# A change to a kernel

A Trainium2 kernel in raw Bass. Each change is traced through the code before it is run; then its result is given, and at the end why.

## The inputs

From the reference program:

~~~python
D_MODEL = 1024
BATCH = 1
SEQ = 256
DEPTH = 1
MIX_WIDTH = D_MODEL
DN_HEADS = 4
DN_HEAD_DIM = MIX_WIDTH // 2 // DN_HEADS
DN_WIDTH = DN_HEADS * DN_HEAD_DIM
CONV_WIDTH = 4
CHUNK = 64
POOL_WINDOWS = (2, 4, 8, 16)
POOL_GROUPS = len(POOL_WINDOWS)
POOL_WIDTH = MIX_WIDTH - DN_WIDTH
POOL_GROUP_DIM = POOL_WIDTH // POOL_GROUPS
IN_WIDTH = 4 * DN_WIDTH + 2 * DN_HEADS + POOL_WIDTH
PEER_HEADS = 8
N_KEYS = 128
N_EXPERTS = N_KEYS * N_KEYS
PEER_QUERY_DIM = 256
PEER_HALF = PEER_QUERY_DIM // 2
PEER_TOPK = 16
PEER_TOKEN_BLOCK = 128
EPS = 1e-6
PLE_DIM = 256
MOBA_HEADS = 8
MOBA_HEAD_DIM = D_MODEL // 16
MOBA_WIDTH = MOBA_HEADS * MOBA_HEAD_DIM
MOBA_BLOCK = 256
MOBA_TOPK = 3
MOBA_Q_CHUNK = 64
RET_HEADS = 4
RET_HEAD_DIM = D_MODEL // 8
RET_WIDTH = RET_HEADS * RET_HEAD_DIM
RET_CHUNK = 256
MIX_WIDTH_2 = MOBA_WIDTH + RET_WIDTH
IN_PROJ_WIDTH = 3 * MOBA_WIDTH + 4 * RET_WIDTH
SEQ_PAD_MULTIPLE = 256
D_FF = 2816
CONV_WIDTH_2 = 3
RMS_EPS = 1e-6
GN_EPS = 1e-5
def setup_inputs(seed=0):
    out = dict(first_inputs(seed))
    for name, value in second_inputs(seed + 1).items():
        if name != "x":
            out[name + "_2"] = value
    return out
def setup_inputs(seed=0):
    import zlib
    import numpy as np
    out = dict(_drawn_inputs(seed))
    spreads = {}
    factors = {'dn_norm_w': 3.133,
     'attn_norm_2': 3.216,
     'ret_norm_2': 7.194,
     'ffn_norm_2': 11.895,
     'conv_b_2': 31.267,
     'ple_norm_2': 200.0,
     'final_norm_2': 23.887,
     'p_2': 8.0,
     'w_ple_2': 8.0,
     'w_ple_gate_2': 8.0}
    for name, (base, spread) in spreads.items():
        noise = np.random.default_rng([zlib.crc32(name.encode()), seed]).standard_normal(out[name].shape)
        drawn = base * np.exp(spread * noise) if base else spread * noise
        out[name] = __import__('jax').numpy.asarray(drawn.astype(out[name].dtype))
    for name, factor in factors.items():
        out[name] = (out[name] * factor).astype(out[name].dtype)
    return out
~~~

## The kernel

This version passes the check below. Parts that the changes do not touch are left out, as marked.

~~~python
import concourse.bass as bass
from concourse import mybir
from contextlib import ExitStack
import numpy as np
F32 = mybir.dt.float32
F32R = mybir.dt.float32r
BF16 = mybir.dt.bfloat16
U32 = mybir.dt.uint32
ALU = mybir.AluOpType
ACT = mybir.ActivationFunctionType
AX = mybir.AxisListType
P = 128
T = 256
TB = T // P
D = 1024
KT = D // P
TW = KT * P
DH = 4
NI = TB * DH
PG = 4
NH = 8
TOPK = 16
NEG = -3.0e38
# ... lines 24 to 31 stand in the diff
N_PROJ1 = 20
W_OUT1 = W_PROJ1 + N_PROJ1
W_QUERY = W_OUT1 + KT
N_QUERY = 2 * NH
W_EXP = W_QUERY + N_QUERY
N_EXP = P
W_UP = W_EXP + N_EXP
W_V2 = W_UP + N_EXP
# ... lines 40 to 49 left out
LEAD = 3
assert N_TILES % 4 == 0
CV = {}
_c = 0
for _n, _w in (("norm_mix", KT), ("conv", 48), ("dn_norm", 1), ("pool_scale", PG), ("norm_ffn", KT), ("norm_mid", KT),
               ("attn_norm", KT), ("ret_norm", RH), ("ffn_norm", KT), ("conv2", 3 * FF), ("conv2_b", FF),
               ("ple_norm", KT), ("final_norm", KT)):
    CV[_n] = _c
    _c += _w
N_CV = _c
SEMS = """ba_row ba_sb gw_hi gw_lo scale_ok sq_sum x_got r_norm rt_ps ident_in norm_r norm_bc qk_rn
qk_bc o_rn o_bc k_used tt_ok attn_ready x_in vec_in c1_in gate_w_in row_in wpool_in keys_in c2_in ple_in
out_done dve_step ones_ready w_hi w_lo w_used raw0 raw1 x_sq ssq norm_ms norm_sqrt norm_h src_hi operand
# ... lines 63 to 69 stand in the diff
    ctx = ExitStack()
    with ctx:
        s = {n: ctx.enter_context(nc.semaphore("s_" + n)) for n in SEMS}
        top = [-(-nc.sbuf_base // 32) * 32]
        slab = ctx.enter_context(nc.sbuf_tensor("slab", [P, (nc.sbuf_bytes_remaining - 64) // 4], F32))
        def place(name, shape, dt=F32, at=None):
            size = int(np.prod(shape)) * (2 if dt == BF16 else 4)
            size = -(-size // 32) * 32
            if at is None:
                at, top[0] = top[0], top[0] + size
            else:
                at[0], at = at[0] + size, at[0]
            return nc.alloc_sbuf_tensor_at(name, [P] + list(shape), dt, offset=at)
# ... lines 83 to 87 left out
        ident = place("ident", [P])
        ones = place("ones", [P])
        vec = place("vec", [N_CV])
        warm = place("warm", [8])
        small = top[0]
        x = place("x", [KT, T])
        pf = place("pf", [2, T])
        aux_end = top[0]
        phi = place("phi", [2, T], F32R)
        plo = place("plo", [2, T], F32R)
        aux = [small]
# ... lines 99 to 119 stand in the diff
        assert end <= nc.sbuf_usable_end, end
        a = [arena]
        h32 = place("h32", [KT, T], at=a)
        sq = place("sq", [KT, T], at=a)
        rstd = place("rstd", [TB], at=a)
        rms = place("rms", [TB], at=a)
        common = a[0]
        cst = place("cst", [11 * P + PG * T], at=a)
# ... lines 128 to 131 left out
        invc = cst[:, 10 * P:10 * P + PG * T].rearrange("p (g t) -> p g t", g=PG)
        CU = cst[:, 10 * P + PG * T:]
        gw = place("gw", [KT, 8], at=a)
        row = place("row", [8], at=a)
        wp = place("wp", [PG, P], at=a)
# ... lines 137 to 143 left out
        pp = place("pp", [PG, PAD + T], at=a)
        pa = place("pa", [PG, PAD + T], at=a)
# ... lines 146 to 152 left out
        X = place("X", I8, at=a)
# ... lines 154 to 216 left out
        def bank(b0, n, base=0):
            return flat[:, b0 * 512 + base:b0 * 512 + base + n]
        def vcol(name, j=0):
            return vec[:, CV[name] + j:CV[name] + j + 1]
        def b3(ap, n):
            return ap.unsqueeze(2).to_broadcast([P, ap.shape[1], n])
        def m3(ap, n):
            return ap.unsqueeze(1).to_broadcast([P, n, ap.shape[1]])
# ... lines 225 to 228 left out
        def _(sp):
# ... lines 230 to 234 left out
            with sp.Fori(1, N_TILES // 4) as i:
                for p in range(2):
                    sp.wait_ge(s["w_hi"], i * 4 + (2 * p - 2))
                    sp.wait_ge(s["w_lo"], i * 4 + (2 * p - 2))
                    sp.dma_start(raw[:, p, :], wts[bass.ds(i * 2 + p, 1), :, :].rearrange("a p n -> p (a n)"))\
# ... lines 240 to 245 left out
        def _(pl):
            pl.dma_start(ident[:, :], c1[:, 11 * P + PG * T:12 * P + PG * T]).then_inc(s["ident_in"], 16)
            pl.dma_start(gw[:, :, :], gate_w).then_inc(s["gate_w_in"], 16)
            pl.dma_start(row[:, :], rows.partition_broadcast(P)).then_inc(s["row_in"], 16)
            pl.dma_start(cst[:, :], c1[:, 0:11 * P + PG * T]).then_inc(s["c1_in"], 16)
            pl.dma_start(wp[:, :, :], w_pool).then_inc(s["wpool_in"], 16)
            blank = pf[:, :, :].rearrange("p a t -> p (a t)")
            nc.gpsimd.memset(blank, 0.0).then_inc(s["zero_ok"], 1)
            pl.wait_ge(s["zero_ok"], 1)
            rows_ = dense.rearrange("(p a b) o -> p a (b o)", p=P, b=2 * T)
            n_rows = rows_.shape[1] // 4
            for part in range(4):
                pl.wait_ge(s["evac"], 4 * part + 2)
                pl.dma_start(rows_[:, part * n_rows:(part + 1) * n_rows, :], m3(blank, n_rows)).then_inc(s["zeroed"], 16)
            pl.wait_ge(s["operand"], 8)
# ... lines 261 to 267 stand in the diff
                if h:
                    pl.wait_ge(s["scat"], 16 * TB * TOPK * h)
                for tb in range(TB):
                    for k in range(TOPK):
                        pl.indirect_dma_start(
                            out=dense, out_offset=bass.IndirectOffsetOnAxis(ap=spot[:, tb, h, k:k + 1], axis=0),
# ... lines 274 to 284 stand in the diff
        def split_hi(act, u, j, quad=None):
            if quad is None:
                if u >= N_TILES:
                    return
                act.wait_ge((s["raw0"], s["raw1"])[j // 2], 16 * (u // 4 + 1))
                if u >= RING:
                    act.wait_ge(s["w_used"], u - RING + 1)
            else:
                act.wait_ge((s["raw0"], s["raw1"])[j // 2], quad * 16 + 16)
                act.wait_ge(s["w_used"], quad * 4 + (j - RING + 1))
            nc.scalar.activation(whi[:, j, :], raw_tile(j // 2, j % 2), ACT.Copy).then_inc(s["w_hi"], 1)
        def split_lo(dve, u, j, quad=None):
            if quad is None:
                if u >= N_TILES:
                    return
                dve.wait_ge(s["w_hi"], u + 1)
                if u >= RING:
                    dve.wait_ge(s["w_used"], u - RING + 1)
            else:
                dve.wait_ge(s["w_hi"], quad * 4 + (j + 1))
                dve.wait_ge(s["w_used"], quad * 4 + (j - RING + 1))
            nc.vector.tensor_tensor(wlo[:, j, :], raw_tile(j // 2, j % 2), whi[:, j, :].bitcast(F32),
                                    ALU.subtract).then_inc(s["w_lo"], 1)
        def products(out_ap, wh, wl, xh, xl, first, last):
            nc.tensor.matmul(out_ap, wh, xh, start=first, stop=False, skip_group_check=True)
# ... lines 310 to 313 left out
        def gemm_tile(pe, j, dst, content=None):
# ... lines 315 to 319 left out
            m.then_inc(s["w_used"], 1)
# ... lines 321 to 346 left out
        def norm_act(act, i, first=0):
# ... lines 348 to 361 left out
        def square_add(dve, ch, i, q):
            dve.wait_ge(s["x_sq"], 4 * i + q + 1)
            ch(nc.vector.tensor_tensor(pair(sq, 0), pair(sq, 0), pair(sq, q), ALU.add))
            if q == 3:
                nc.vector.tensor_tensor(sq[:, 0, :], sq[:, 0, :], sq[:, 1, :], ALU.add).then_inc(s["sq_sum"], 1)
# ... lines 367 to 386 left out
        def norm_dve(dve, ch, i, first=1):
# ... lines 388 to 399 left out
            nc.vector.tensor_scalar(rms[:, :], bank(2, TB), 1.0 / D, EPS, ALU.mult, ALU.add).then_inc(s["norm_ms"], 1)
# ... lines 401 to 422 left out
        def operand_act(act, n, src, q):
            if n in NORM_OP:
                act.wait_ge(s["norm_h"], 4 * NORM_OP.index(n) + q + 1)
            if n:
                act.wait_ge(s["w_used"], USED_BEFORE[n])
            nc.scalar.activation(pair(ahi, q), pair(src, q), ACT.Copy).then_inc(s["src_hi"], 1)
# ... lines 429 to 437 left out
        def _(pe):
            tm = nc.tensor.matmul
            norm_pe(pe, 0)
            for u in range(N_PROJ1):
                pe.wait_ge(s["w_lo"], u + 1)
# ... lines 443 to 558 left out
            for h in range(DH):
                o = bank(6, P, base=h * T + P)
                tm(o, S1[:, h, :], qd[:, h, :], start=True, stop=False)
                tm(o, Wv[:, DH + h, :], attnT[:, DH + h, :], start=False, stop=True).then_inc(s["o_ps"], 1)
# ... lines 563 to 576 left out
            for n in range(KT):
                pe.wait_ge(s["w_lo"], W_OUT1 + n + 1)
# ... lines 579 to 597 left out
            for j in range(4):
                pe.wait_ge(s["w_lo"], W_QUERY + j + 1)
# ... lines 600 to 606 left out
            with pe.Fori(1, N_QUERY // 4) as i:
                for j in range(4):
                    pe.wait_ge(s["w_lo"], i * 4 + (W_QUERY + j + 1))
# ... lines 610 to 613 left out
                    scores((j - 1) % 4, kk[:, bass.ds(i * 4 + (j - 1), 1), :].rearrange("p a n -> p (a n)"))
            pe.wait_ge(s["evac"], W_EXP)
            pe.wait_ge(s["scores"], N_QUERY - 2)
            scores(3, kk[:, N_QUERY - 1, :])
            def hidden(j, r):
                gemm_tile(pe, j, bank(r, T))
            for n in range(4):
                pe.wait_ge(s["w_lo"], W_EXP + n + 1)
# ... lines 622 to 632 stand in the diff
                m.then_inc(s["w_used"], 1)
            with pe.Fori(0, N_EXP // 4) as i:
                for n in range(4):
                    pe.wait_ge(s["w_lo"], i * 4 + (W_UP + n + 1))
                    pe.wait_ge(s["p_split"], i * 4 + (n + 1))
                    add_outer(n, phi[:, n % 2, :], plo[:, n % 2, :])
            pe.wait_ge(s["gelu"], N_EXP)
            for k in range(KT):
                u = W_V2 + k
                pe.wait_ge(s["w_lo"], u + 1)
# ... lines 643 to 645 left out
                for tb in range(TB):
                    for half in range(2):
                        m = products(bank(2 * tb + half, 512), ahi[:, k, tb * P:(tb + 1) * P],
                                     alo[:, k, tb * P:(tb + 1) * P], whi[:, j, half * 512:(half + 1) * 512],
                                     wlo[:, j, half * 512:(half + 1) * 512], k == 0, k == KT - 1)
                m.then_inc(s["w_used"], 1)
# ... lines 652 to 656 left out
            for n in range(N_QK2):
                pe.wait_ge(s["w_lo"], W_QK2 + n + 1)
# ... lines 659 to 667 left out
            def att_scores(h):
                r0, jt = MD * (h % 2), h // 2
                rows_ = slice(r0, r0 + MD)
                if h >= 2:
                    pe.wait_ge(s["s_max"], h - 1)
                tm(bank(2 + h % 2, P), qk2[rows_, jt, 0:P], qk2[rows_, 4 + jt, 0:P], start=True, stop=True)
                tm(bank(2 + h % 2, T, base=P), qk2[rows_, jt, P:T], qk2[rows_, 4 + jt, 0:T], start=True, stop=True)\
                    .then_inc(s["s_ps"], 1)
# ... lines 676 to 683 left out
            def att_out(h):
# ... lines 685 to 692 left out
                tm(o[:, P:T], vh(1), pT[:, h % 2, 2 * P:3 * P], start=False, stop=True).then_inc(s["ao_ps"], 1)
            def ret_scores(r):
                pe.wait_ge(s["evac2"], N_QK2 + 8)
                pe.wait_ge(s["s_max"], MH)
# ... lines 697 to 702 left out
            for n in range(N_RET2):
                if n + 1 < MH:
                    att_scores(n + 1)
                pe.wait_ge(s["w_lo"], W_RET2 + n + 1)
# ... lines 707 to 715 left out
            for r in range(RH):
# ... lines 717 to 721 left out
                tm(o(1), rS[:, r, T:T + P], vr(1), start=False, stop=True).then_inc(s["ro_ps"], 1)
# ... lines 723 to 725 left out
            for k in range(KT):
                pe.wait_ge(s["w_lo"], W_OUT2 + k + 1)
# ... lines 728 to 736 left out
            for f in range(FF):
                u = W_FF + (3 * f - 1 if f else 0)
                v = f % 2
                for n in range(2):
                    pe.wait_ge(s["w_lo"], u + n + 1)
# ... lines 742 to 746 left out
                if f:
                    pe.wait_ge(s["w_lo"], u + 3)
                    pe.wait_ge(s["ff_split"], f)
                    add_outer((u + 2) % 4, phi[:, (f - 1) % 2, :], plo[:, (f - 1) % 2, :])
            pe.wait_ge(s["w_lo"], W_PLE)
            pe.wait_ge(s["ff_split"], FF)
            add_outer((W_PLE - 1) % 4, phi[:, (FF - 1) % 2, :], plo[:, (FF - 1) % 2, :])
            def embedding(i):
                pe.wait_ge(s["w_lo"], W_PLE + i + 1)
# ... lines 756 to 759 left out
                m.then_inc(s["w_used"], 1)
# ... lines 761 to 766 left out
            for n in range(KT):
                u = W_PLEG + n
                pe.wait_ge(s["w_lo"], u + 1)
# ... lines 770 to 774 left out
        def _(act):
# ... lines 776 to 779 left out
            def hi_for(u):
                split_hi(act, u + LEAD, (u + LEAD) % 4)
            act.wait_ge(s["gate_w_in"], 16)
            A(gw_hi[:, :, :], gw[:, :, :], ACT.Copy).then_inc(s["gw_hi"], 1)
            for u in range(N_PROJ1):
                hi_for(u)
                act.wait_ge(s["w_used"], u + 1)
                if u < 12:
                    A(qkv[:, u, :], bank(u % 2, T), ACT.Copy, scale=vcol("conv", 3 * 12 + u))
                    A(qraw[:, u, 3:], bank(u % 2, T), ACT.Copy).then_inc(s["evac"], 1)
                elif u < 16:
                    A(zs[:, u - 12, :], bank(u % 2, T), ACT.Silu).then_inc(s["evac"], 1)
                else:
                    A(pp[:, u - 16, PAD:], bank(u % 2, T), ACT.Copy).then_inc(s["evac"], 1)
                if u == 3:
# ... lines 795 to 800 left out
                    A(col["ea"], row[:, 4:8], ACT.Exp).then_inc(s["gate_ea"], 1)
# ... lines 802 to 810 left out
                if u == 8:
# ... lines 812 to 816 left out
                    A(col["kd"], X[:, 0:DH, P - 1:P].rearrange("p h n -> p (h n)"), ACT.Exp).then_inc(s["gexp"], 1)
# ... lines 818 to 823 left out
                if u == 18:
                    act.wait_ge(s["AnT"], 1)
                    A(AnT[:, :, :], i4(4), ACT.Copy).then_inc(s["AnT_sb"], 1)
            for l in range(1, 7):
                for c in range(TB):
                    act.wait_ge(s["U"], 2 * l - 1 + c)
                    A(of(Us, c), of(i4(2), c), ACT.Copy).then_inc(s["U_sb"], 1)
            act.wait_ge(s["w_ps"], 1)
            A(of(Wv, 0), of(i4(2), 0), ACT.Copy).then_inc(s["w_sb"], 1)
            act.wait_ge(s["kcd_ps"], 1)
            A(kcdT[:, :, :], i4(4)[:, 0:DH, :], ACT.Copy).then_inc(s["kcd_sb"], 1)
            act.wait_ge(s["w_ps"], 2)
            A(of(Wv, 1), of(i4(2), 1), ACT.Copy).then_inc(s["w_sb"], 1)
            act.wait_ge(s["s1_ps"], 1)
            A(S1[:, :, :], i4(5)[:, 0:DH, :], ACT.Copy).then_inc(s["s1_sb"], 1)
# ... lines 839 to 860 left out
            for j in range(4):
                hi_for(W_QUERY + j)
                act.wait_ge(s["w_used"], W_QUERY + j + 1)
                A(qs[:, j, :], bank(j % 2, T), ACT.Copy).then_inc(s["evac"], 1)
                if j:
                    act.wait_ge(s["sc_ps"], j)
                    A(sc[:, :, j - 1, :], bank(2 + (j - 1) % 2, T).rearrange("p (b n) -> p b n", b=TB), ACT.Copy)\
                        .then_inc(s["scores"], 1)
            with act.Fori(1, N_QUERY // 4) as i:
                for j in range(4):
                    split_hi(act, None, (j + LEAD) % 4, i + (W_QUERY // 4 + (1 if j + LEAD >= 4 else 0)))
                    act.wait_ge(s["w_used"], i * 4 + (W_QUERY + j + 1))
                    act.wait_ge(s["sc_ps"], i * 4 + (j - 3))
                    A(qs[:, j, :], bank(j % 2, T), ACT.Copy).then_inc(s["evac"], 1)
                    act.wait_ge(s["sc_ps"], i * 4 + j)
                    A(sc[:, :, bass.ds(i * 4 + (j - 1), 1), :].rearrange("p b a n -> p b (a n)"),
                      bank(2 + (j - 1) % 2, T).rearrange("p (b n) -> p b n", b=TB), ACT.Copy).then_inc(s["scores"], 1)
            act.wait_ge(s["sc_ps"], N_QUERY)
            A(sc[:, :, N_QUERY - 1, :], bank(3, T).rearrange("p (b n) -> p b n", b=TB), ACT.Copy).then_inc(s["scores"], 1)
            row_of = lambda e: ea[:, e, :] if isinstance(e, int) else \
                ea[:, bass.ds(e, 1), :].rearrange("p a t -> p (a t)")
            def gelu(n, quad=None):
                u = W_EXP + n + LEAD
                if quad is None:
                    split_hi(act, u, u % 4)
                    act.wait_ge(s["w_used"], W_EXP + n + 1)
                    A(row_of(n), bank(n % 2, T), ACT.Gelu).then_inc(s["gelu"], 1)
                else:
# ... lines 889 to 925 stand in the diff
                squares(act, 2, q)
            hi_for(W_V2)
            A(warm[:, 2:3], ones[:, 0:1], ACT.Sqrt)
            for u in range(W_V2 + 1, W_V2 + 4):
                hi_for(u)
            norm_root(act, 2)
            hi_for(W_V2 + 4)
            for q in range(4):
                squares(act, 3, q)
            for u in range(W_V2 + 5, W_QK2):
                hi_for(u)
            norm_root(act, 3)
            hi_for(W_QK2)
            hi_for(W_QK2 + 1)
            act.wait_ge(s["w_used"], W_QK2)
            act.wait_ge(s["scale_ok"], 1)
            for b0 in range(4):
                m = A(vv[:, b0 // 2, (b0 % 2) * 512:(b0 % 2 + 1) * 512], bank(b0, 512), ACT.Copy,
                      scale=r_col[:, 0, b0 // 2:b0 // 2 + 1])
            m.then_inc(s["v_sb"], 1)
            for u in range(W_QK2 + 2, W_RET2):
                hi_for(u)
            def att_pt(h):
# ... lines 949 to 951 left out
                A(pT[:, h % 2, :], bank(4 + h % 2, 3 * P), ACT.Copy).then_inc(s["pt_sb"], 1)
            def att_exp(h):
                act.wait_ge(s["s_max"], h + 1)
# ... lines 955 to 958 left out
                A(pr[:, h % 2, P:3 * P], sS[:, h % 2, P:3 * P], ACT.Exp, bias=mx[:, h, 3:4], scale=MD ** -0.5,
                  accum_out=sums[:, h, 1:2]).then_inc(s["s_exp"], 1)
# ... lines 961 to 988 left out
            for f in range(FF):
# ... lines 990 to 999 left out
                if f >= 2:
                    act.wait_ge(s["w_used"], W_FF + 3 * (f - 1) + 2)
                A(phi[:, f % 2, :], pf[:, f % 2, :], ACT.Copy).then_inc(s["ff_hi"], 1)
                if f == 2:
                    act.wait_ge(s["ple_in"], 16)
                    A(pthi[:, :, :], pt[:, :, :], ACT.Copy).then_inc(s["ple_hi"], 1)
# ... lines 1006 to 1009 left out
            for n in range(KT):
                hi_for(W_PLEG + n)
                act.wait_ge(s["w_used"], W_PLEG + n + 1)
# ... lines 1013 to 1017 left out
        def _(dve):
# ... lines 1019 to 1026 left out
            def lo_for(u):
                split_lo(dve, u + LEAD, (u + LEAD) % 4)
# ... lines 1029 to 1031 left out
            V.tensor_tensor(gw_lo[:, :, :], gw[:, :, :], gw_hi[:, :, :].bitcast(F32), ALU.subtract).then_inc(s["gw_lo"], 1)
            for n in range(N_PROJ1):
                lo_for(n)
                if n < 12:
# ... lines 1036 to 1039 left out
                    V.scalar_tensor_tensor(qkv[:, n, :], qraw[:, n, 0:T], vcol("conv", n), qkv[:, n, :],
                                           ALU.mult, ALU.add).then_inc(s["conv_done"], 1)
                if n == 1:
                    dve.wait_ge(s["ba_row"], 1)
                    V.tensor_copy(ba[0:8, :], bank(3, T, base=T)[0:8, :]).then_inc(s["ba_sb"], 1)
# ... lines 1045 to 1052 left out
                if n == 4:
# ... lines 1054 to 1057 left out
                    V.tensor_copy(gbc[:, :, :], b3(col["g"], P)).then_inc(s["g_ready"], 1)
# ... lines 1059 to 1097 left out
                if n == 17:
                    dve.wait_ge(s["kvt"], 1)
                    V.tensor_tensor(kdec[:, :, :], i4(2)[:, 0:DH, :], b3(col["kd"], P), ALU.mult)
                    V.tensor_tensor(kbg[:, :, :], i4(2)[:, DH:NI, :], b3(col["bg"], P), ALU.mult).then_inc(s["k_used"], 1)
                if n == 19:
                    dve.wait_ge(s["AnT_sb"], 1)
                    V.tensor_tensor(AmT[1][:, :, :], AnT[:, :, :], m3(LMT[1], NI), ALU.mult).then_inc(s["amt"], 2)
                    ch(V.tensor_tensor(TT[:, :, :], AnT[:, :, :], m3(LMT[0], NI), ALU.mult))
                    V.tensor_tensor(TT[:, :, :], TT[:, :, :], m3(ident[:, :], NI), ALU.add).then_inc(s["tt_ok"], 2)
                    dve.wait_ge(s["kvt"], 2)
                    V.tensor_tensor(vb[:, :, :], i4(6), b3(col["beta"], P), ALU.mult).then_inc(s["kv_ready"], 1)
# ... lines 1109 to 1112 left out
            for l in range(1, 7):
                for c in range(TB):
                    dve.wait_ge(s["Tp"], 2 * l - 1 + c)
                    if l < 6:
                        V.tensor_tensor(of(Tm, c), of(Tm, c), of(i4(4), c), ALU.add).then_inc(s["amt"], 1)
                    V.tensor_tensor(of(TT, c), of(TT, c), of(i4(6), c), ALU.add).then_inc(s["tt_ok"], 1)
# ... lines 1119 to 1131 left out
                if l == 5:
                    V.tensor_tensor(pa[:, :, PAD:], pa[:, :, PAD:], pp[:, :, PAD:], ALU.subtract).then_inc(s["pooled"], 1)
            dve.wait_ge(s["vn_ps"], 1)
            dve.wait_ge(s["w_sb"], 2)
            V.tensor_tensor(of(Wv, 1), of(Wv, 1), i4(4)[:, 0:DH, :], ALU.subtract).then_inc(s["vn_sb"], 1)
# ... lines 1137 to 1139 left out
            V.tensor_scalar(col["o_ms"], bank(2, NI), 1.0 / P, EPS, ALU.mult, ALU.add).then_inc(s["o_ms"], 1)
# ... lines 1141 to 1151 left out
            for n in range(KT):
                u = W_OUT1 + n
                lo_for(u)
                dve.wait_ge(s["w_used"], u + 1)
                V.tensor_tensor(x[:, n, :], x[:, n, :], bank(n % 2, T), ALU.add).then_inc(s["evac"], 1)
# ... lines 1157 to 1161 left out
            def next_tile(n=1):
                for _ in range(n):
                    lo_for(at[0])
                    at[0] += 1
# ... lines 1166 to 1184 left out
            over_k = lambda ap: ap.unsqueeze(3).to_broadcast([P, TB, TOPK, TOPK])
            over_j = lambda ap: ap.unsqueeze(2).to_broadcast([P, TB, TOPK, TOPK])
            eq3 = eq[:, :, :, :].rearrange("p b k j -> p (b k) j")
            cand4 = cand[:, :, :].rearrange("p b (k j) -> p b k j", k=TOPK)
            def candidates(h):
                dve.wait_ge(s["scores"], 2 * h + 2)
                top16(lambda k: v16[:, k[0], k[1], :], lambda k: i16[:, k[0], k[1], :],
                      lambda k: sc[:, k[0], 2 * h + k[1], :], [(tb, c) for tb in range(TB) for c in range(2)], 0.28)
                ch(V.tensor_tensor(cand4, over_k(v16[:, :, 0, :]), over_j(v16[:, :, 1, :]), ALU.add))
                spend(0.7)
            def choose(h):
                best = cv[:, h % 2, :, :]
# ... lines 1197 to 1203 stand in the diff
                V.tensor_scalar(cj[:, 0, :, :], ci[:, :, :], 4, None, ALU.logical_shift_right)
                ch(V.tensor_scalar(cj[:, 1, :, :], ci[:, :, :], 15, None, ALU.bitwise_and))
                ch(V.tensor_copy(cf[:, :, :, :], cj[:, :, :, :]))
# ... lines 1207 to 1226 stand in the diff
                ch(V.reciprocal(gsum[:, 2, :], gsum[:, 1, :]))
                V.tensor_tensor(gate[:, :, h, :], soft, b3(gsum[:, 2, :], TOPK), ALU.mult).then_inc(s["pick"], 1)
                spend(0.5)
            dve.wait_ge(s["seeded"], 1)
            for h in range(NH):
                candidates(h)
                if h:
# ... lines 1234 to 1288 stand in the diff
            for q in range(4):
                for k in (2 * q, 2 * q + 1):
                    m = V.tensor_scalar(h32[:, k, :], bank(4, T, base=k * T), wm[:, k:k + 1], None, ALU.mult)
                m.then_inc(s["norm_h"], 1)
                if q:
                    operand_dve(dve, 3, h32, q - 1)
            operand_dve(dve, 3, h32, 3)
            lo_for(W_V2)
# ... lines 1297 to 1300 left out
            for u in range(W_V2 + 1, W_V2 + 4):
                lo_for(u)
            def norm_inverse(i):
                dve.wait_ge(s["ssq"], i + 1)
                V.tensor_scalar(rms[:, :], bank(6, TB), 1.0 / D, EPS, ALU.mult, ALU.add).then_inc(s["norm_ms"], 1)
# ... lines 1306 to 1310 left out
            lo_for(W_V2 + 4)
# ... lines 1312 to 1328 left out
            def scaled(u, b0, dst):
                dve.wait_ge(s["w_used"], u + 1)
# ... lines 1331 to 1337 left out
            def att_norm(h):
                dve.wait_ge(s["s_exp"], h + 1)
# ... lines 1340 to 1346 left out
            def att_bias(h):
                dve.wait_ge(s["s_ps"], h + 1)
                if h >= 2:
                    dve.wait_ge(s["s_exp"], h - 1)
# ... lines 1351 to 1354 left out
                V.tensor_scalar(mx[:, h, 2:4], mx[:, h, 0:2], -(MD ** -0.5), None, ALU.mult).then_inc(s["s_max"], 1)
# ... lines 1356 to 1371 left out
            for p in range(2):
# ... lines 1373 to 1377 left out
                V.tensor_tensor(of4(ro), o, b3(rst[:, 0, 4 * p:4 * p + 4], P), ALU.subtract).then_inc(s["rxc"], 1)
# ... lines 1379 to 1381 left out
            V.tensor_scalar(rst[:, 1, :], rst[:, 1, :], 1.0 / P, 1e-5, ALU.mult, ALU.add).then_inc(s["r_ms"], 1)
# ... lines 1383 to 1385 left out
            V.tensor_tensor(ro[:, :, :], ro[:, :, :], b3(rst[:, 2, :], P), ALU.mult).then_inc(s["r_norm"], 1)
# ... lines 1387 to 1399 left out
            for f in range(FF):
# ... lines 1401 to 1403 left out
                dve.wait_ge(s["w_used"], u + 1)
# ... lines 1405 to 1410 left out
                V.scalar_tensor_tensor(fu[:, v, 2:T], up[:, 0:T - 2], vcol("conv2", f), fu[:, v, 2:T],
                                       ALU.mult, ALU.add).then_inc(s["ff_conv"], 1)
                lo_for(u + 1)
                dve.wait_ge(s["w_used"], u + 2)
# ... lines 1415 to 1431 left out
            for n in range(KT):
# ... lines 1433 to 1435 left out
                V.tensor_tensor(x[:, n, :], x[:, n, :], gs[:, n, :], ALU.add).then_inc(s["ple_add"], 1)
# ... lines 1437 to 1439 left out
def columns(w):
    n = w.shape[1] // P
    return np.ascontiguousarray(w.reshape(KT, P, n, P).transpose(2, 1, 0, 3)).reshape(n, P, TW)
def rows_of(w):
    return w.reshape(-1, P, TW)
def interleaved(first, second, third=None):
    last = third if third is not None else second
    head = [first] if third is None else [first, second]
    out = []
    for e in range(len(first) + 1):
        if e < len(first):
            out += [h[e] for h in head]
        if e:
            out.append(last[e - 1])
    return np.stack(out)
def pack(v):
    return np.ascontiguousarray(v.reshape(-1, P).T)
def constants():
    i = np.arange(P)
    low = np.float32(-1e30)
    blk = lambda l: ((i[:, None] >> (l + 1)) == (i[None, :] >> (l + 1))) & (((i[:, None] >> l) & 1) == 1) \
        & (((i[None, :] >> l) & 1) == 0)
    c1 = [i[:, None] <= i[None, :], np.where(i[:, None] > i[None, :], 0, low), blk(0)] + [blk(l).T for l in range(7)]
# ... lines 1463 to 1469 stand in the diff
        log_g = np.log(1.0 - 2.0 ** (-5.0 - r))
        d = np.where(q >= k, np.exp(log_g * np.maximum(q - k, 0)), 0.0) * P ** -0.5
        ret += [d[0:P, :], d[P:, P:]]
    dist = np.where(q <= k, (q - k).astype(np.float64), -1e30)
    c2 = np.concatenate(ret + [dist[0:P, 0:P], dist[P:, :]], axis=1).astype(np.float32)
    return c1, c2
def kernel(**a):
    import concourse.bacc as bacc
    from concourse.bass_utils import run_bass_kernel_spmd as run
    a = {k: np.asarray(v) for k, v in a.items()}
    w_in, w_in2 = a["w_in"][0], a["w_in_2"][0]
    c1, c2 = constants()
    m, r = 512, 512
    k_first = lambda w: np.concatenate([w[..., 512:1024], w[..., 0:512], w[..., 1024:]], axis=-1)
    tiles = [
        columns(k_first(w_in[:, 0:4 * 512])), columns(w_in[:, 4 * 512 + 8:]),
        columns(a["w_out"][0]), columns(a["w_query"][0]),
        np.ascontiguousarray(a["expert_down"][0].reshape(N_EXP, P, KT, P).transpose(0, 3, 2, 1)).reshape(N_EXP, P, TW),
        rows_of(a["expert_up"][0]),
        rows_of(np.concatenate([w_in2[:, 2 * m:3 * m], w_in2[:, 3 * m + 2 * r:3 * m + 3 * r]], axis=1)),
        columns(w_in2[:, 0:2 * m]),
        columns(np.concatenate([w_in2[:, 3 * m:3 * m + 2 * r], w_in2[:, 3 * m + 3 * r:]], axis=1)),
# ... lines 1492 to 1520 left out
    got = run(nc, [{"in_" + n: v for n, v in arrays.items()}], core_ids=[0]).results[0]["out_0_dram"]
    return np.ascontiguousarray(got.transpose(1, 0, 2).reshape(D, T).T).reshape(1, T, D)
~~~

## The check

Each version is built for the chip and then run in the instruction-level simulator with its race detector on. The run must end, and the outputs must be finite and agree with the reference within bounds. A version can fail by a data race, a semaphore race, a deadlock, NaN or inf, wrong values, a read of memory that it has not written, or a refusal by the build. The simulator fills memory that was never written with NaN and refuses most reads of bytes that still belong to an earlier tile. The race detector takes semaphore waits and drains, with what follows from them, as order. Queue order serves between TensorE's matmuls and transposes, except in the row-tile case below; on another engine it does not order a compute instruction's write after an earlier compute instruction's read, whatever the distance. It also counts as data races, when nothing orders them, two engines on one PSUM bank and 32-partition quadrant, reads included; two matmuls from different row tiles of one tiling mode into one bank and quadrant; and two Pool instructions in which different Q7 cores both read or both write the same 16 partitions, the cores being counted from each operand's start partition. A wait on an engine's compute instruction covers its earlier compute instructions. Most reads of SBUF or PSUM bytes last written under another tensor's name are refused, padding included.

## Change 1, to the kernel above

~~~diff
--- before.py
+++ after.py
@@ -24,8 +24,14 @@
 EPS = 1e-6
 MH, MD = 8, 64
 RH = 4
-BEAT = 1.5
-EXP_AT = (0, 8, 20, 32, 44, 56, 68, 80)
+BEAT = 1.66
+EXP_AT = (0, 8, 20, 28, 40, 48, 60, 72)
+SPLIT = 56
+GT = 4
+N_GROUPS = T // GT
+CHOSEN_AT = 76
+GROUPS_AT = 80
+GROUPS_OF = (2, 1, 1)
 FF = 2816 // P
 PAD = 16
 W_PROJ1 = 0
@@ -63,7 +69,7 @@
 evac conv_done silu_done qk_sq qk_ss qk_ms qk_sqrt qk_norm ba gate_in gate_sig gate_e gate_l gate_ea
 g_ready gb gsub gexp kk qkt kvt kv_ready An_ready AnT AnT_sb amt U U_sb Tp w_ps w_sb kcd_ps kcd_sb s1_ps
 s1_sb vn_ps vn_sb o_ps o_sq o_ss o_ms o_sqrt mix_dn pooled pool_ps mix_pool sc_ps scores seeded cv_ready
-cv_exp zero_ok zeroed count_in pick scat gd0 gd1 g_mul gelu p_hi p_split s_ps s_max s_exp
+cv_exp zero_ok zeroed count_in pick scat gd0 gd1 idxT idxT_sb gate_parts oh_eq oh1 g_ps g_mul gelu p_hi p_split s_ps s_max s_exp
 s_norm pt_ps pt_sb ao_ps ao_sb v_sb rs_ps rs_sb ro_ps rxc r_sq r_ms r_sqrt mix_ret evac2 rg_done ff_conv
 ff_gelu ff_mul ff_hi ff_split ple_gate ple_hi ple_op ple_add""".split()
 def program(nc, x_t, vecs, wts, c1, gate_w, rows, w_pool, keys, c2, ple_t, out):
@@ -99,21 +105,35 @@
         v16 = place("v16", [TB, 2, TOPK], at=aux)
         i16 = place("i16", [TB, 2, TOPK], U32, at=aux)
         i16f = place("i16f", [TB, 2, TOPK], at=aux)
+        b = list(aux)
         cand = place("cand", [TB, TOPK * TOPK], at=aux)
+        eq = place("eq", [TB, TOPK, TOPK], at=b)
         cv = place("cv", [2, TB, TOPK], at=aux)
         ci = place("ci", [TB, TOPK], U32, at=aux)
         cj = place("cj", [2, TB, TOPK], U32, at=aux)
         cf = place("cf", [2, TB, TOPK], at=aux)
-        eq = place("eq", [TB, TOPK, TOPK], at=aux)
-        key = place("key", [2, TB, TOPK], at=aux)
+        key = place("key", [2, TB, NH, TOPK], at=aux)
         gsum = place("gsum", [3, TB], at=aux)
+        count = place("count", [P + TB], at=aux)
+        assert aux[0] <= small + 4 * KT * T
+        aux = [small + 4 * KT * T]
         gate = place("gate", [TB, NH, TOPK], at=aux)
         spot = place("spot", [TB, NH, TOPK], U32, at=aux)
-        count = place("count", [TOPK + TB], at=aux)
+        assert aux[0] <= aux_end
+        aux = [small]
+        kT = place("kT", [2, T], BF16, at=aux)
+        gT = place("gT", [3, T], BF16, at=aux)
+        grest = place("grest", [T], at=aux)
+        iota = place("iota", [P, GT], BF16, at=aux)
+        oh2 = place("oh2", [2, P, GT], BF16, at=aux)
         assert aux[0] <= small + 4 * KT * T
+        aux = [aux_end]
+        oh1 = place("oh1", [2, 3, SPLIT, GT], BF16, at=aux)
+        oheq = place("oheq", [2, SPLIT, GT], BF16, at=aux)
+        assert aux[0] <= top[0]
         aux = [small]
         gd = place("gd", [2, 4, T], at=aux)
-        assert aux[0] <= aux_end
+        assert aux[0] <= small + 4 * KT * T
         arena = top[0]
         ea = place("ea", [N_EXP, T])
         end = top[0]
@@ -261,7 +281,7 @@
             pl.dma_start(kk[:, :, :], keys).then_inc(s["keys_in"], 16)
             pl.wait_ge(s["seeded"], 1)
             pl.wait_ge(s["norm_h"], 8)
-            pl.dma_start(count[:, :], c1[:, 12 * P + PG * T:12 * P + PG * T + TOPK + TB]).then_inc(s["count_in"], 16)
+            pl.dma_start(count[:, :], c1[:, 12 * P + PG * T:13 * P + PG * T + TB]).then_inc(s["count_in"], 16)
             pl.wait_ge(s["zeroed"], 64)
             for h in range(NH):
                 pl.wait_ge(s["pick"], h + 1)
@@ -274,11 +294,11 @@
                             in_=gate[:, tb, h, k:k + 1], in_offset=None, compute_op=ALU.add).then_inc(s["scat"], 16)
             pl.wait_ge(s["scat"], 16 * TB * TOPK * NH)
             by_tile = dense.rearrange("(n p t) o -> p n (t o)", p=P, t=T)
-            for quad in range(N_EXP // 4):
-                if quad >= 2:
-                    pl.wait_ge(s["g_mul"], 4 * (quad - 1))
-                pl.dma_start(gd[:, quad % 2, :, :], by_tile[:, 4 * quad:4 * quad + 4, :])\
-                  .then_inc((s["gd0"], s["gd1"])[quad % 2], 16)
+            for quad in range(SPLIT // 4, N_EXP // 4):
+                n = quad - SPLIT // 4
+                pl.wait_ge(s["g_mul"], N_GROUPS + (4 * (n - 1) if n >= 2 else 0))
+                pl.dma_start(gd[:, n % 2, :, :], by_tile[:, 4 * quad:4 * quad + 4, :])\
+                  .then_inc((s["gd0"], s["gd1"])[n % 2], 16)
             pl.wait_ge(s["p_split"], N_EXP)
             pl.dma_start(cs2[:, :], c2).then_inc(s["c2_in"], 16)
             pl.dma_start(pt[:, :, :], ple_t).then_inc(s["ple_in"], 16)
@@ -622,11 +642,44 @@
                 if n >= 2:
                     pe.wait_ge(s["gelu"], n - 1)
                 hidden(n, n % 2)
-            with pe.Fori(1, N_EXP // 4) as i:
+            with pe.Fori(1, CHOSEN_AT // 4) as i:
                 for n in range(4):
                     pe.wait_ge(s["w_lo"], i * 4 + (W_EXP + n + 1))
                     pe.wait_ge(s["gelu"], i * 4 + (n - 1))
                     hidden(n, n % 2)
+            for n in range(CHOSEN_AT, GROUPS_AT):
+                pe.wait_ge(s["w_lo"], W_EXP + n + 1)
+                pe.wait_ge(s["gelu"], n - 1)
+                hidden(n % 4, n % 2)
+                if n == CHOSEN_AT:
+                    pe.wait_ge(s["pick"], NH)
+                    for q in range(3):
+                        for tb in range(TB):
+                            picks = (key[:, 0, tb], key[:, 1, tb], gate[:, tb])[q].rearrange("p h k -> p (h k)")
+                            m = nc.tensor.transpose(bank(2, P, base=q * T + tb * P), picks, ident[:, :])
+                    m.then_inc(s["idxT"], 1)
+            def gate_group(j):
+                for t in range(GT):
+                    for part in range(3):
+                        m = tm(bank(2 + j, SPLIT, base=t * SPLIT), oh2[:, j, :, t], oh1[:, j, part, :, t],
+                               start=part == 0, stop=part == 2)
+                m.then_inc(s["g_ps"], 1)
+            pe.wait_ge(s["gate_parts"], 1)
+            def gated_steps(i, first=False):
+                g = 0
+                for n in range(12):
+                    for _ in range(GROUPS_OF[n % 3]):
+                        pe.wait_ge(s["oh1"], i * 16 + (g + 1))
+                        if not first or g >= 2:
+                            pe.wait_ge(s["g_mul"], i * 16 + (g - 1))
+                        gate_group(g % 2)
+                        g += 1
+                    pe.wait_ge(s["w_lo"], i * 12 + (W_EXP + GROUPS_AT + n + 1))
+                    pe.wait_ge(s["gelu"], i * 12 + (GROUPS_AT + n - 1))
+                    hidden(n % 4, n % 2)
+            gated_steps(0, True)
+            with pe.Fori(1, (N_EXP - GROUPS_AT) // 12) as i:
+                gated_steps(i)
             def add_outer(j, xh, xl):
                 for k in range(KT):
                     m = products(bank(4, T, base=k * T), *w_k(j, k), xh, xl, False, False)
@@ -889,37 +942,49 @@
                     split_hi(act, None, u % 4, quad + u // 4)
                     act.wait_ge(s["w_used"], quad * 4 + (W_EXP + n + 1))
                     A(row_of(quad * 4 + n), bank(n % 2, T), ACT.Gelu).then_inc(s["gelu"], 1)
-            def p_hi(n, quad=None):
+            def p_hi(n, quad=None, gated=0):
                 if quad is None:
-                    act.wait_ge(s["g_mul"], n + 1)
+                    act.wait_ge(s["g_mul"], N_GROUPS)
                     if n >= 2:
                         act.wait_ge(s["w_used"], W_UP + n - 1)
                     A(phi[:, n % 2, :], row_of(n), ACT.Copy).then_inc(s["p_hi"], 1)
                 else:
-                    act.wait_ge(s["g_mul"], quad * 4 + (n + 1))
+                    if gated:
+                        act.wait_ge(s["g_mul"], quad * 4 + (N_GROUPS - SPLIT + n + 1))
                     act.wait_ge(s["w_used"], quad * 4 + (W_UP + n - 1))
                     A(phi[:, n % 2, :], row_of(quad * 4 + n), ACT.Copy).then_inc(s["p_hi"], 1)
             act.wait_ge(s["seeded"], 1)
             for h in range(NH):
                 act.wait_ge(s["cv_ready"], h + 1)
                 A(cv[:, h % 2, :, :], cv[:, h % 2, :, :], ACT.Exp).then_inc(s["cv_exp"], 1)
-                until = EXP_AT[h + 1] if h + 1 < NH else N_EXP - 4
-                if until > EXP_AT[h]:
-                    with act.Fori(EXP_AT[h] // 4, until // 4) as i:
-                        for n in range(4):
-                            gelu(n, i)
-            for n in range(N_EXP - 4, N_EXP):
+                until = EXP_AT[h + 1] if h + 1 < NH else CHOSEN_AT
+                with act.Fori(EXP_AT[h] // 4, until // 4) as i:
+                    for n in range(4):
+                        gelu(n, i)
+            for n in range(CHOSEN_AT, GROUPS_AT):
                 gelu(n)
-                if n == N_EXP - 3:
-                    p_hi(0)
+                if n == CHOSEN_AT:
+                    act.wait_ge(s["idxT"], 1)
+                    A(kT[:, :, :], bank(2, 2 * T).rearrange("p (q t) -> p q t", q=2), ACT.Copy)
+                    A(gT[:, 0, :], bank(3, T), ACT.Copy).then_inc(s["idxT_sb"], 1)
+            with act.Fori(GROUPS_AT // 4, N_EXP // 4 - 1) as i:
+                for n in range(4):
+                    gelu(n, i)
+            for n in range(N_EXP - 4, N_EXP - 1):
+                gelu(n)
+            hi_for(W_UP - 1)
+            p_hi(0)
+            act.wait_ge(s["w_used"], W_UP)
+            A(row_of(N_EXP - 1), bank((N_EXP - 1) % 2, T), ACT.Gelu).then_inc(s["gelu"], 1)
             split_hi(act, W_UP + LEAD, (W_UP + LEAD) % 4)
             for n in range(1, 4):
                 p_hi(n)
                 split_hi(act, W_UP + n + LEAD, (W_UP + n + LEAD) % 4)
-            with act.Fori(1, N_EXP // 4) as i:
-                for n in range(4):
-                    p_hi(n, i)
-                    split_hi(act, None, (W_UP + n + LEAD) % 4, i + (W_UP + n + LEAD) // 4)
+            for first, last, gated in ((4, SPLIT, 0), (SPLIT, N_EXP, 1)):
+                with act.Fori(first // 4, last // 4) as i:
+                    for n in range(4):
+                        p_hi(n, i, gated)
+                        split_hi(act, None, (W_UP + n + LEAD) % 4, i + (W_UP + n + LEAD) // 4)
             act.wait_ge(s["p_split"], N_EXP)
             for q in range(4):
                 operand_act(act, 3, h32, q)
@@ -1197,7 +1262,7 @@
                 top16(lambda tb: best[:, tb, :], lambda tb: ci[:, tb, :], lambda tb: cand[:, tb, :], [0, 1], 0.42)
                 ch(V.tensor_copy(gsum[:, 0, :], best[:, :, 0]))
                 V.tensor_tensor(best, best, b3(gsum[:, 0, :], TOPK), ALU.subtract).then_inc(s["cv_ready"], 1)
-                assert at[0] + LEAD - 1 - W_EXP <= EXP_AT[h] + LEAD - 1, (h, at[0])
+                assert at[0] - W_EXP <= EXP_AT[h], (h, at[0] - W_EXP)
                 spend(0.3)
             def locate(h):
                 V.tensor_copy(i16f[:, :, :, :], i16[:, :, :, :])
@@ -1207,20 +1272,21 @@
                 spend(0.5)
                 if h == 0:
                     dve.wait_ge(s["count_in"], 16)
+                    dve.wait_ge(s["zeroed"], 64)
                 for c in range(2):
                     ch(V.tensor_tensor(eq3, b3(cf[:, c, :, :].rearrange("p b k -> p (b k)"), TOPK),
                                        m3(count[:, 0:TOPK], TB * TOPK), ALU.is_equal))
                     spend(0.7)
                     ch(V.tensor_tensor(eq[:, :, :, :], eq[:, :, :, :], over_j(i16f[:, :, c, :]), ALU.mult))
                     spend(0.7)
-                    ch(V.tensor_reduce(out=key[:, c, :, :].rearrange("p b k -> p (b k)"), in_=eq3, op=ALU.add, axis=AX.X))
+                    ch(V.tensor_reduce(out=key[:, c, :, h, :], in_=eq[:, :, :, :], op=ALU.add, axis=AX.X))
                     spend(0.7)
-                ch(V.scalar_tensor_tensor(key[:, 0, :, :], key[:, 0, :, :], float(P), key[:, 1, :, :], ALU.mult, ALU.add))
-                V.scalar_tensor_tensor(spot[:, :, h, :], key[:, 0, :, :], float(T), b3(count[:, TOPK:], TOPK),
-                                       ALU.mult, ALU.add)
+                where = cf[:, 0, :, :]
+                ch(V.scalar_tensor_tensor(where, key[:, 0, :, h, :], float(P), key[:, 1, :, h, :], ALU.mult, ALU.add))
+                V.scalar_tensor_tensor(spot[:, :, h, :], where, float(T), b3(count[:, P:], TOPK), ALU.mult, ALU.add)
                 spend(0.3)
             def weigh(h):
-                assert at[0] + LEAD - 1 - W_EXP >= EXP_AT[h], (h, at[0])
+                assert at[0] - W_EXP > EXP_AT[h], (h, at[0] - W_EXP)
                 dve.wait_ge(s["cv_exp"], h + 1)
                 soft = cv[:, h % 2, :, :]
                 ch(V.tensor_reduce(out=gsum[:, 1, :], in_=soft, op=ALU.add, axis=AX.X))
@@ -1234,55 +1300,92 @@
                     weigh(h - 1)
                 choose(h)
                 locate(h)
-            next_tile(3)
+            next_tile(max(0, W_EXP + EXP_AT[NH - 1] + 1 - at[0]))
             weigh(NH - 1)
-            next_tile((W_EXP - at[0]) % 4)
-            assert at[0] % 4 == 0 and at[0] + 4 < W_UP, at[0]
-            with dve.Fori(at[0] // 4, W_UP // 4 - 1) as i:
-                for j in range(4):
-                    split_lo(dve, None, (j + LEAD) % 4, i + (j + LEAD) // 4)
+            assert at[0] <= W_EXP + CHOSEN_AT, at[0] - W_EXP
+            next_tile(W_EXP + CHOSEN_AT + 1 - at[0])
+            def one_hots(t, j):
+                v1, v2 = (kT[:, q, bass.ds(t, GT)] if not isinstance(t, int) else kT[:, q, t:t + GT] for q in range(2))
+                V.tensor_tensor(oh2[:, j, :, :], iota[:, :, :], m3(v2, P), ALU.is_equal)
+                V.tensor_tensor(oheq[:, j, :, :], iota[:, 0:SPLIT, :], m3(v1, SPLIT), ALU.is_equal)\
+                 .then_inc(s["oh_eq"], 1)
+            def first_keys_gated(g, t, j):
+                dve.wait_ge(s["oh_eq"], g + 1)
+                v = gT[:, :, t:t + GT] if isinstance(t, int) else gT[:, :, bass.ds(t, GT)]
+                V.tensor_tensor(oh1[:, j, :, :, :], oheq[:, j, :, :].unsqueeze(1).to_broadcast([P, 3, SPLIT, GT]),
+                                v.unsqueeze(2).to_broadcast([P, 3, SPLIT, GT]), ALU.mult).then_inc(s["oh1"], 1)
+            def lay_out(n, i=None):
+                g, t = (n, n * GT) if i is None else (i * 16 + n, i * (16 * GT) + n * GT)
+                if i is not None or n >= 2:
+                    dve.wait_ge(s["g_ps"], g - 1)
+                one_hots(t, n % 2)
+                first_keys_gated(g, t, n % 2)
+            def apply_gates(n, i=None):
+                g, t = (n, n * GT) if i is None else (i * 16 + n, i * (16 * GT) + n * GT)
+                dve.wait_ge(s["g_ps"], g + 1)
+                v = ea[:, 0:SPLIT, :].rearrange("p e t -> p t e")
+                v = v[:, t:t + GT, :] if isinstance(t, int) else v[:, bass.ds(t, GT), :]
+                V.tensor_tensor(v, v, bank(2 + n % 2, GT * SPLIT).rearrange("p (t e) -> p t e", t=GT), ALU.mult)\
+                 .then_inc(s["g_mul"], 1)
+            dve.wait_ge(s["idxT_sb"], 1)
+            ch(V.tensor_tensor(grest[:, :], bank(3, T), gT[:, 0, :], ALU.subtract))
+            ch(V.tensor_copy(gT[:, 1, :], grest[:, :]))
+            ch(V.tensor_tensor(gT[:, 2, :], grest[:, :], gT[:, 1, :], ALU.subtract))
+            V.tensor_copy(iota[:, :, :], b3(count[:, 0:P], GT)).then_inc(s["gate_parts"], 1)
+            dve.wait_ge(s["gate_parts"], 1)
+            next_tile()
+            lay_out(0)
+            next_tile()
+            lay_out(1)
+            next_tile(W_EXP + GROUPS_AT - at[0])
+            assert at[0] == W_EXP + GROUPS_AT
+            def hidden_steps(i, last=False):
+                base = W_EXP + GROUPS_AT + LEAD
+                g = 0
+                for n in range(12):
+                    split_lo(dve, None, (base + n) % 4, i * 3 + (base + n) // 4)
+                    for _ in range(GROUPS_OF[n % 3]):
+                        if not last or g + 2 < 16:
+                            lay_out(g + 2, i)
+                        apply_gates(g, i)
+                        g += 1
+            rounds = (N_EXP - GROUPS_AT) // 12
+            with dve.Fori(0, rounds - 1) as i:
+                hidden_steps(i)
+            hidden_steps(rounds - 1, True)
             row_of = lambda e: ea[:, e, :] if isinstance(e, int) else \
                 ea[:, bass.ds(e, 1), :].rearrange("p a t -> p (a t)")
-            def apply(n, oct_=None):
-                got = (s["gd0"], s["gd1"])[n // 4 % 2]
-                if oct_ is None:
-                    dve.wait_ge(got, n // 8 * 16 + 16)
-                    e = n
-                else:
-                    dve.wait_ge(got, oct_ * 16 + (n // 8 * 16 + 16))
-                    e = oct_ * 8 + n
+            OCT = SPLIT // 8
+            def apply(n, oct_):
+                dve.wait_ge((s["gd0"], s["gd1"])[n // 4 % 2], (oct_ + (n // 8 - OCT + 1)) * 16)
+                e = oct_ * 8 + n
                 V.tensor_tensor(row_of(e), row_of(e), gd[:, n // 4 % 2, n % 4, :], ALU.mult).then_inc(s["g_mul"], 1)
-            def p_lo(n, oct_=None):
-                if oct_ is None:
-                    dve.wait_ge(s["p_hi"], n + 1)
-                    e = n
-                else:
-                    dve.wait_ge(s["p_hi"], oct_ * 8 + (n + 1))
-                    e = oct_ * 8 + n
-                V.tensor_tensor(plo[:, n % 2, :], row_of(e), phi[:, n % 2, :].bitcast(F32), ALU.subtract)\
+            def p_lo(n, oct_):
+                dve.wait_ge(s["p_hi"], oct_ * 8 + (n + 1))
+                V.tensor_tensor(plo[:, n % 2, :], row_of(oct_ * 8 + n), phi[:, n % 2, :].bitcast(F32), ALU.subtract)\
                  .then_inc(s["p_split"], 1)
-            lo_for(W_UP - 4)
-            dve.wait_ge(s["gelu"], 2)
-            apply(0)
-            lo_for(W_UP - 3)
-            apply(1)
-            dve.wait_ge(s["g_mul"], 1)
-            p_lo(0)
-            lo_for(W_UP - 2)
-            lo_for(W_UP - 1)
+            def output_step(n, oct_, first, last):
+                if n + 2 >= first:
+                    apply(n + 2, oct_)
+                if n + 1 < last:
+                    p_lo(n + 1, oct_)
+                u = W_UP + n + LEAD
+                split_lo(dve, None, u % 4, oct_ * 2 + u // 4)
+            dve.wait_ge(s["g_mul"], N_GROUPS)
             dve.wait_ge(s["gelu"], N_EXP)
-            def output_step(n, oct_=None):
-                u = W_UP + n + LEAD
-                if oct_ is not None or n + 2 < N_EXP:
-                    apply(n + 2, oct_)
-                if oct_ is not None or n + 1 < N_EXP:
-                    p_lo(n + 1, oct_)
-                split_lo(dve, None, u % 4, oct_ * 2 + u // 4) if oct_ is not None else lo_for(u - LEAD)
-            with dve.Fori(0, N_EXP // 8 - 1) as i:
+            p_lo(0, 0)
+            with dve.Fori(0, OCT - 1) as o:
                 for n in range(8):
-                    output_step(n, i)
-            for n in range(N_EXP - 8, N_EXP):
-                output_step(n)
+                    output_step(n, o, 16, 16)
+            for n in range(8):
+                output_step(n, OCT - 1, 8, 16)
+            with dve.Fori(OCT, N_EXP // 8 - 1) as o:
+                for n in range(8):
+                    output_step(n, o, 0, 16)
+            for n in range(6):
+                output_step(n, N_EXP // 8 - 1, 0, 16)
+            for n in range(6, 8):
+                output_step(n, N_EXP // 8 - 1, 16, 8)
             dve.wait_ge(s["w_used"], W_V2)
             ch(V.tensor_tensor(wm[:, :], vec[:, CV["norm_mid"]:CV["norm_mid"] + KT],
                                vec[:, CV["attn_norm"]:CV["attn_norm"] + KT], ALU.mult))
@@ -1463,7 +1566,7 @@
     t = np.arange(T)
     inv = [np.broadcast_to(np.float32(1) / np.minimum(t + 1, 2 << g).astype(np.float32), (P, T)) for g in range(PG)]
     c1 = np.concatenate([np.asarray(m, np.float32) for m in c1 + inv + [np.where(i[:, None] <= i[None, :], 0, low),
-                                                                np.eye(P), np.broadcast_to(i[0:TOPK], (P, TOPK)), i[:, None], i[:, None] + P]], axis=1)
+                                                                np.eye(P), np.broadcast_to(i, (P, P)), i[:, None], i[:, None] + P]], axis=1)
     q, k = np.arange(T)[None, :], np.arange(T)[:, None]
     ret = []
     for r in range(RH):
~~~

### Trace

1. Hunks in order.
 - Constants: BEAT, EXP_AT, SPLIT=56, GT=4, N_GROUPS=64, CHOSEN_AT=76, GROUPS_AT=80, GROUPS_OF.
 - SEMS: six new names.
 - Layout: `eq` over `cand`, larger `key` and `count`, `gate`/`spot` over `pf`, then `kT gT grest iota oh2` over the first area, `oh1 oheq` over phi/plo, and `gd`.
 - Pool: larger count load; gd loads from quad 14.
 - PE: transposes into banks 2, 3; gate groups into banks 2, 3.
 - ACT: p_hi gating, kT/gT copies, new tail order.
 - DVE: locate with per-head keys, one-hots, gate application, output steps.
 - Host: c1 gains a 128-wide count.

2. Layout bytes from `small`. v16, i16 and i16f end at 768; cand and eq 768–2816; cv to 3072; ci 3200; cj 3456; cf 3712; key (2·2·8·16·4=2048) 5760; gsum 5792; count (520 padded to 544) 6336, under 8192. gate and spot take 8192–10240, exactly aux_end. The second set is kT 0–1024, gT 2560, grest 3584, iota 4608, oh2 6656. oh1 is 2688 and oheq 896, so 3584 of the 4096 bytes of phi and plo. gd is 8192. All asserts hold, and `arena` does not move.

3. Does `eq` overwrite `cand` too early? choose reads cand in `top16`, then `ch(V.tensor_copy(gsum...` follows. The body of `ch` is left out; its use on dependent DVE pairs, and the `dve_step` semaphore, indicate that it waits. The eq write comes after that. The next head writes cand after `ch(V.tensor_reduce(out=key...`. Each name is fully rewritten before its read.

4. gate/spot over `pf`: Pool's zeroing DMAs read `blank`, which is pf. The new `dve.wait_ge(s["zeroed"], 64)` in locate(0) precedes the first spot write, and weigh is later. Four DMAs give 64. They wait on evac up to 14 and on Pool's own memset of `blank` (`zero_ok`), so that wait cannot cycle.

5. Locate. `where = cf[:, 0]` is written after cf[:,0] was last read at c=0, with chained steps between. The reduce has output [P,2,16] and input [P,2,16,16]. `count[:, P:]` has two columns; c1 holds 13P+PG·T+2 columns, matching the DMA slice. count lies in old x bytes, as before, behind seeded and norm_h.

6. The build asserts depend on `spend`, whose lines are left out. The printed spends plus an assumed five steps per top16 item give roughly 16 per head, or 9.8 tiles at 1.66. If the start is near −8, choose(h) lands near -1.7, 8.1, 17.9, 27.7, 37.5, 47.3, 57.1, 66.9, against 0, 8, 20, 28, 40, 48, 60, 72. This is consistent after rounding down. weigh comes one candidates step later and exceeds its bounds; weigh(7) is padded by next_tile. Nothing printed contradicts the asserts, though they are not proved.

7. Deadlock around Exp: at choose(h), at ≤ EXP_AT[h] means the last lo tile is EXP_AT[h]+2, whose hi comes from gelu(EXP_AT[h]−1), before Exp(h). For h=7, lo_for(72) needs hi tile 75 from gelu(72), after Exp(7); cv_ready 8 has already been given. That closes.

8. CHOSEN_AT: DVE's last lo_for(76) needs hi 79, issued at the start of gelu(76). PE runs hidden 76, waits pick 8, transposes and raises idxT. ACT copies and raises idxT_sb. DVE then makes grest, gT parts and iota. Banks 2, 3 were last read for scores; DVE waited scores 16 before pick 8. The transpose columns are q·256+tb·128: q=0,1 in bank 2 and q=2 in bank 3. kT reads 512 columns of bank 2, gT reads bank 3. DVE reads bank 3 after idxT_sb, and PE's next write there waits gate_parts. No collision.

9. Overlay in that phase: kT and gT overwrite v16..cand, whose last DVE reads precede pick 8. grest covers cv and cf, last used before pick 8. iota covers key, which PE has read (idxT). oh2 covers count, still read by the iota copy; `dve.wait_ge(s["gate_parts"], 1)` stands before lay_out(0). Pool's scatters read gate and spot, which sit above 8192. All closed.

10. Group loop. DVE has laid out groups 0 and 1 and split through tile 82; base gives tile 83. PE n=0: oh1≥1, group 0; oh1≥2, group 1; hidden 80. DVE n=0: tile 83 needs used 79, done; lay_out(2) needs g_ps≥1; apply 0; lay_out(3); apply 1. PE n=1: group 2 needs oh1 3 and g_mul 1, both given. DVE n=1 needs tile 80 used, independent of group 2. PE n=3: groups 4, 5 need oh1 5, 6 and g_mul 3, 4, given by DVE n=1 and n=2. Round i=2: group 32 needs oh1 33 and g_mul 31. Last round: 16 groups, layout stops at g+2=15, totals 64. No cycle appears.

11. Races in the loop. oh2[j] and oh1[j] are rewritten after g_ps≥g−1. oheq[j]: the earlier read belongs to group g−2's oh1 instruction, which PE waited for before that group, so the same wait orders it. oheq is read after oh_eq≥g+1. PE's oh1 wait covers the earlier oh2 write. Bank 2+j is rewritten only after g_mul≥g−1. apply touches ea rows 0–55, complete through idxT_sb, while ACT writes rows from 80.

12. Legality and values. Keys up to 127 are exact in bf16. Three bf16 parts carry the gate nearly whole. The products are bf16×bf16 into fp32, [128 picks]×[128 second keys] by 56, four slices making 224 columns in one bank. Each slice's group ends before the next start, so the bank-wide bit clearing that the Trainium skill's PSUM page gives for first_mm hurts none. The oh1 product has three free dimensions, as the cand addition has. Partition = second key and row = first key match dense's `n p t`.

13. ACT tail: gelu(124..126) issue hi 127–129, then `hi_for(W_UP - 1)` hi 130, before p_hi(0). DVE's last step splits tile 130. PE hidden 127 needs gelu 126, met by gelu(125). p_hi(0) needs g_mul 64, and DVE gets there without gelu(127). phi overlays oh1: g_mul 64 follows g_ps 64, so PE is finished. plo over oheq: DVE itself waits g_mul 64.

14. Output steps. p_lo(0), then octets 0–5 without apply; octet 6 applies e=56, 57 at n=6, 7; p_lo(56) needs p_hi(56), which waits g_mul 56+9=65, given at n=6. Octets 7–14 apply 58–121; the last applies 122–127 and p_lo reaches 127. The final split is W_V2+2, then `lo_for(W_V2)` gives W_V2+3. Buffer reuse in phi/plo goes through w_used.

15. gd: quad 14 gives n=0, gd0, waiting g_mul 64, when every overlaid buffer is dead. e=56 has slot 0 and waits 16; e=64 waits (8+0−7+1)·16=32. Reuse at n=2 waits 68, the four applies. Consistent.

16. Weighing: the riskiest new access is oh2 over `count`, closed by the gate_parts wait, and next phi over oh1, closed by g_mul N_GROUPS. What remains is the unseen `spend` arithmetic and register expressions such as `g - 1`. No fault was found, so a pass is expected.

Verdict before the run: it passes the check (chance of passing: 82 in 100).

### Result

The version passed the check. It also gave the right result on a Trainium2 chip.

## Why change 1 passed

A near version deadlocked:

~~~text
DeadlockException: Deadlock detected!
simulate(): machine quiescent with 41 timeline(s) still parked — deadlock:
  core 0 I-11152: parked on SemWait { wait: SyncWait { sync_type: semaphore, id: 131, ant_name: Some("s_w_hi"), wait_mode: sem_ge_imm, wait_value: Some(175), wait_reg: None }, receive_overhead_ns: 11 }
  core 0 I-172: parked on SemWait { wait: SyncWait { sync_type: semaphore, id: 131, ant_name: Some("s_w_hi"), wait_mode: sem_ge_reg, wait_value: None, wait_reg: Some("SP_tmp_158") }, receive_overhead_ns: 0 }
[cut]
~~~

From that version to this one:

~~~diff
--- before.py
+++ after.py
@@ -971,8 +971,10 @@
                 for n in range(4):
                     gelu(n, i)
-            for n in range(N_EXP - 4, N_EXP):
-                if n == N_EXP - 1:
-                    p_hi(0)
+            for n in range(N_EXP - 4, N_EXP - 1):
                 gelu(n)
+            hi_for(W_UP - 1)
+            p_hi(0)
+            act.wait_ge(s["w_used"], W_UP)
+            A(row_of(N_EXP - 1), bank((N_EXP - 1) % 2, T), ACT.Gelu).then_inc(s["gelu"], 1)
             split_hi(act, W_UP + LEAD, (W_UP + LEAD) % 4)
             for n in range(1, 4):
~~~

The closest place to a break is the end of the expert phase on the scalar engine. `p_hi(0)` waits for `act.wait_ge(s["g_mul"], N_GROUPS)`, that is 64. DVE gives the 64th increment in the last trip of `hidden_steps(rounds - 1, True)`, but that trip runs `split_lo` before `apply_gates`. With W_EXP = 44 and W_UP = 172, `base` is 127; for n = 11 and i = 3 the tile is 174, so DVE first waits for `w_hi` 175.

`hi_for(W_UP - 1)` splits tile 171 + 3 = 174, and it stands before `p_hi(0)`. It raises `w_hi` to 175, DVE does the last apply, `g_mul` reaches 64, and `p_hi(0)` goes on. The GELU of the last row needs none of this and can follow.

The near version ran `p_hi(0)` before `gelu(n)` at n = 127, and that `gelu` held the split of tile 174. The scalar engine waited for `g_mul` 64 with `w_hi` at 174, while DVE waited for 175. The message shows `s_w_hi` with the immediate 175, as the unrolled last round gives; I-11152 is therefore likely this DVE wait. I-172, on `SP_tmp_158`, is likely SP's raw-tile loop held up behind it. The rule, that in-order queues each waiting on a later instruction of the other never finish, follows from the code.

The trace in hindsight. The forecast was right. Step 13 decided it: "then `hi_for(W_UP - 1)` hi 130, before p_hi(0)", with DVE's last step splitting tile 130, counted from W_EXP, which is tile 174. That is the edge the near version lacked, although step 16 ranked the `oh2` and phi overlays as riskier.



Step 6 rested on the left-out `spend` and a guessed start near −8; step 3 rested on the left-out body of `ch`. The result settles that the build asserts hold and that the detector saw no race in the overlays on that run. The chip result was also right.

To carry over. When a wait on another engine's progress is moved ahead of work in an in-order queue, list what that work would have signalled and check that the awaited engine needs none of it before its final increment; here a weight-tile split inside a GELU step was needed.
